# A change to a kernel

A Trainium2 kernel in raw Bass. Each change is traced through the code before it is run; then its result is given, and at the end why.

## The inputs

From the reference program:

~~~python
D_MODEL = 1024
BATCH = 1
SEQ = 256
DEPTH = 2
MEM_LEN = 256
EPS = 1e-6
ROPE_BASE = 10000.0
RET_HEADS = 4
RET_DK = 128
RET_DV = 256
RET_CHUNK = 128
SWA_Q_HEADS = 16
SWA_KV_HEADS = 2
SWA_HD = 64
SWA_WINDOW = 128
MEM_HEADS = 4
MEM_HD = 256
D_FF = 2816
N_BRANCH = 3
RET_QK_W = RET_HEADS * RET_DK
RET_V_W = RET_HEADS * RET_DV
SWA_Q_W = SWA_Q_HEADS * SWA_HD
SWA_KV_W = SWA_KV_HEADS * SWA_HD
MEM_Q_W = MEM_HEADS * MEM_HD
SPLITS = [RET_QK_W, RET_QK_W, RET_V_W, RET_V_W, SWA_Q_W, SWA_KV_W, SWA_KV_W, MEM_Q_W, N_BRANCH * D_MODEL]
IN_W = sum(SPLITS)
SPLIT_POINTS = [sum(SPLITS[:i + 1]) for i in range(len(SPLITS) - 1)]
NEG_INF = -1e30
kernel_name = "hybrid_retention_swa_sink_memory_macaron"
_drawn_inputs = setup_inputs
def setup_inputs(seed: int = 0) -> dict:
    key = jax.random.key(seed)
    ks = jax.random.split(key, 24)
    L, D, F = DEPTH, D_MODEL, D_FF
    def w(k, shape, fan_in):
        return jax.random.normal(k, shape, jnp.float32) * (fan_in ** -0.5)
    def gain(k, shape):
        return 1.0 + 0.02 * jax.random.normal(k, shape, jnp.float32)
    return {
        "x": jax.random.normal(ks[0], (BATCH, SEQ, D), jnp.float32),
        "mem": jax.random.normal(ks[1], (BATCH, MEM_LEN, D), jnp.float32),
        "norm_ffn1": gain(ks[2], (L, D)),
        "ffn1_w1": w(ks[3], (L, D, F), D),
        "ffn1_w3": w(ks[4], (L, D, F), D),
        "ffn1_w2": w(ks[5], (L, F, D), F),
        "norm_mix": gain(ks[6], (L, D)),
        "w_in": w(ks[7], (L, D, IN_W), D),
        "ret_gn": gain(ks[8], (L, RET_V_W)),
        "swa_sinks": 0.5 * jax.random.normal(ks[9], (L, SWA_Q_HEADS), jnp.float32),
        "norm_mem": gain(ks[10], (L, D)),
        "w_mem_kv": w(ks[11], (L, D, 2 * MEM_Q_W), D),
        "w_up_ret": w(ks[12], (L, RET_V_W, D), RET_V_W),
        "w_up_swa": w(ks[13], (L, SWA_Q_W, D), SWA_Q_W),
        "w_up_mem": w(ks[14], (L, MEM_Q_W, D), MEM_Q_W),
        "w_o": w(ks[15], (L, D, D), D),
        "norm_ffn2": gain(ks[16], (L, D)),
        "ffn2_w1": w(ks[17], (L, D, F), D),
        "ffn2_w3": w(ks[18], (L, D, F), D),
        "ffn2_w2": w(ks[19], (L, F, D), F),
        "norm_final": gain(ks[20], (D,)),
    }
def setup_inputs(seed=0):
    import zlib
    import numpy as np
    out = dict(_drawn_inputs(seed))
    spreads = {}
    factors = {'norm_ffn1': 2.939,
     'norm_mix': 2.793,
     'ret_gn': 6.356,
     'swa_sinks': 18.412,
     'norm_mem': 8.0,
     'norm_ffn2': 5.133,
     'norm_final': 8.732}
    for name, (base, spread) in spreads.items():
        noise = np.random.default_rng([zlib.crc32(name.encode()), seed]).standard_normal(out[name].shape)
        drawn = base * np.exp(spread * noise) if base else spread * noise
        out[name] = __import__('jax').numpy.asarray(drawn.astype(out[name].dtype))
    for name, factor in factors.items():
        out[name] = (out[name] * factor).astype(out[name].dtype)
    return out
~~~

## The kernel

This version passes the check below. Parts that the changes do not touch are left out, as marked.

~~~python
from contextlib import ExitStack
import numpy as np
import concourse.bass as bass
from concourse import mybir
F32 = mybir.dt.float32
F32R = mybir.dt.float32r
BF16 = mybir.dt.bfloat16
ACT = mybir.ActivationFunctionType
ALU = mybir.AluOpType
AXX = mybir.AxisListType.X
P = 128
D = 1024
SEQ = 256
MEM = 256
DEPTH = 2
EPS = 1e-6
DFF = 2816
KT = D // P
TT = SEQ // P
BLK = 512
UB = 4
UW = UB * BLK
FC = 256
NCH = DFF // FC
RING = 3
RAW_MORE = 4
PARTS = [slice(0, UW // 2), slice(UW // 2, UW)]
RET_H, RET_DK, RET_DV = 4, 128, 256
SWA_H, SWA_KV, HD, WIN = 16, 2, 64, 128
GRP = 4
NGRP = SWA_H // GRP
MEM_H, MEM_HD = 4, 256
W_IN_AT = {"rq": 0, "rk": 512, "rv": 1024, "rg": 2048, "sq": 3072, "skv": 4096, "mq": 4352, "gl": 5376}
CHUNKS = ["mk0", "sq0", "sq1", "skv", "mk1", "mv0", "mv1", "rq0", "rk0", "rv0", "rv1", "rg0", "rg1",
          "gs0", "gs1", "us0", "us1", "mq0", "mq1", "gr0", "gr1", "ur0", "ur1", "gm0", "gm1", "um0",
          "um1", "wo0", "wo1"]
FFN_UNITS = 3 * NCH
MIX_UNITS = 2 * len(CHUNKS) - 1
NU = 2 * FFN_UNITS + MIX_UNITS
MIX_AT = FFN_UNITS
FFN2_AT = FFN_UNITS + MIX_UNITS
UNITS = [(c, u, u == (c != "skv")) for c in CHUNKS[:-2] for u in range(1 if c == "skv" else 2)]
UNITS += [(c, u, u == 1) for u in range(2) for c in CHUNKS[-2:]]
UNIT_AT = {(c, u): i for i, (c, u, _) in enumerate(UNITS)}
MIX_PAIRS = {"sq": ("sq0", "sq1"), "rk": ("rq0", "rk0"), "rv": ("rv0", "rv1"), "rg": ("rg0", "rg1"),
             "gs": ("gs0", "gs1"), "mq": ("mq0", "mq1"), "gr": ("gr0", "gr1"), "gm": ("gm0", "gm1")}
SCHEDULE = """
mk0.1+xt0 mk1.0+xt1 mk1.1 skv.0 sq1.0 mkt S_sum S_hi S_lo sq0.0 skt sq0.1 sq1.1 mv0.0 sqt rk:5 s0 mv0.1 mv1.0 e0 s1 mv1.1 rk:1 rk:3 e1 pt0 rk:6 mv_out rv0.0 pv0 pt1 rk:7 rk:2 s2 rk:4 rg:5 pv1 rotq rv0.1 rg:1 e2 s3 rv1.0 rg:3 rotk pt2 rg:6 rqt rv1.1 e3 rg:2 rkt pv2 rg:7 mq1.0 rg:4 gs:5 pt3 gs:1 gs:3 rs gs:6 pv3 gs:2 st mq1.1 gs:7 ro re gs:4 us0.0 us0.1 mq0.0 mq0.1 gr:1 us1.0 gr:5 mqt gr:3 us1.1 mkT_in gr:6 rt gr:2 gr:7 ur0.0 ur0.1 gr:4 mv_in gm:5 ms me gm:1 ur1.0 mn gm:3 ur1.1 mpt gm:6 mpv gm:7 gm:2 um0.0 gm:4 um0.1 x_in um1.0 mg0 um1.1 wo0.0 mg1 wo1.0 wo0.1 wo1.1+yt0
""".split()
PAIR_OF, STEPS = {}, []
for _t in SCHEDULE:
    _head, *_inside = _t.split("+")
    if ":" in _head:
        _k, _n = _head.split(":")
        STEPS.append(("prod", 0, _k, int(_n)))
        PAIR_OF |= {_c: (_k, _j) for _j, _c in enumerate(MIX_PAIRS[_k])}
    elif "." in _head:
        _c, _u = _head.split(".")
        STEPS.append(("unit", UNIT_AT[_c, int(_u)], _c, int(_u), _c == "skv" or _u == "1", _inside))
    else:
        STEPS.append(("step", _head))
MIX_ITEMS = [s if s[0] == "prod" else ("mix", s[1]) for s in STEPS if s[0] != "step"]
assert len(SCHEDULE) == len(set(SCHEDULE))
FIRST_MIX, LAST_DOWN = MIX_AT - 1, MIX_AT
PAIRS = {0: list(dict.fromkeys(s[2] for s in STEPS if s[0] == "prod")),
         1: [(2, 3), (4, 5), (6, 7), (8, 9)],
         2: [(2, 3), (5, 6), (7, 8), (9, 10)]}
FFN_ORDER = {(0, 1): """
u0.0 u0.1 u1.0 g0 u1.1 d0 g1 p0:5 p0:1 p0:3 p0:6 d1 p0:2 p0:7 p1:5 p0:4 g3 p1:3 p1:1 g2 d3 p1:6 p1:2 p1:7 p2:5 d2 g5 p1:4 p2:3 p2:1 g4 p2:6 p2:2 d5 p2:7 p3:5 p2:4 p3:3 g7 p3:1 d4 p3:6 d7 p3:7 g6 p3:2 p3:4 d6 u10.0 g9 u10.1 g8 d9 d8 g10 mix d10
""".split(), (0, 2): """
u0.0 u0.1 u1.0 g0 u1.1 d0 p0:5 p0:1 g1 p0:3 p0:6 u4.0 u4.1 p0:7 d1 p0:2 p0:4 p1:5 g4 p1:1 p1:3 g3 d4 p1:6 g2 p1:2 p1:7 p2:5 d3 p1:4 d2 g5 p2:1 g6 p2:3 p2:6 p2:2 d5 p2:7 p3:5 d6 p2:4 g8 p3:3 p3:1 g7 p3:6 p3:2 d8 p3:7 d7 g10 p3:4 d10 g9 d9
""".split(), (1, 1): """
u0.0 u0.1 u1.0 g0 u1.1 d0 g1 p0:5 p0:1 p0:3 p0:6 d1 p0:2 p0:7 p1:5 p0:4 g3 p1:3 p1:1 g2 d3 p1:6 p1:2 p1:7 p2:5 d2 g5 p1:4 p2:3 p2:1 g4 p2:6 p2:2 d5 p2:7 p3:5 p2:4 p3:3 g7 p3:1 d4 p3:6 d7 p3:7 g6 p3:2 p3:4 d6 u10.0 g9 u10.1 g8 d9 d8 g10 mix d10
""".split(), (1, 2): """
u0.0 u0.1 u1.0 g0 u1.1 d0 p0:5 p0:1 g1 p0:3 p0:6 u4.0 u4.1 p0:7 d1 p0:2 p0:4 p1:5 g4 p1:1 p1:3 g3 d4 p1:6 g2 p1:2 p1:7 p2:5 d3 p1:4 d2 g5 p2:1 g6 p2:3 p2:6 p2:2 d5 p2:7 p3:5 d6 p2:4 g8 p3:3 p3:1 g7 p3:6 p3:2 d8 p3:7 d7 g10 p3:4 d10 g9 d9
""".split()}
S_AFTER = {(0, 1): (1, 2, 3), (0, 2): (0, 1, 2), (1, 1): (0, 1, 2), (1, 2): (0, 1, 2)}
WEIGHT = {1: "11", 5: "12", 3: "22", 6: "12", 7: "22", 4: "12", 2: "21"}
SUMS = {5: "11", 6: "22", 7: "12", 4: "21"}
SUM_EARLY = {7: 1}
LAST_USE = {"11": (5, 1), "12": (4,), "21": (2,), "22": (7,)}
ADDED = {(0, 'gm'): (7,), (0, 'gr'): (7,), (0, 'gs'): (7, 4), (0, 'rg'): (6, 7, 4), (0, 'rk'): (7, 4), (1, 0): (7, 4), (1, 1): (6, 7, 4), (1, 2): (7, 4), (1, 3): (6, 7, 4), (2, 0): (6, 7, 4), (2, 1): (6, 7), (2, 2): (6, 7, 4), (2, 3): (6, 7, 4)}
def needs(l, pair, m):
    first = 1 if AT[l][(*pair, 1)] < AT[l][(*pair, 5)] else 5
    if m == first:
        return ("12", "11") if m == 5 else ("11",)
    return {5: ("12",), 3: ("22",), 2: ("21",)}.get(m, ())
def added(pair):
    return ADDED[pair[1:3]]
def ffn_steps(l, f):
    def step(t):
        if t == "mix":
            return "mix", 0
        kind, rest = t[0], t[1:]
        if kind == "p":
            k, n = rest.split(":")
            return "prod", f, int(k), int(n)
        if kind == "u":
            c, h = rest.split(".")
            return "up", f, int(c), int(h)
        return {"g": "gt", "d": "down"}[kind], f, int(rest)
    return [step(t) for t in FFN_ORDER[l, f]]
ITEMS = [[s for s in ffn_steps(l, 1) + MIX_ITEMS + ffn_steps(l, 2) if s[0] != "gt"] for l in range(DEPTH)]
NI = len(ITEMS[0])
AT = [{s: i for i, s in enumerate(items)} for items in ITEMS]
DOWNS = {(l, f): [s[2] for s in ITEMS[l] if s[:2] == ("down", f)] for l in range(DEPTH) for f in (1, 2)}
S_STEPS = {(l, f): [ITEMS[l][AT[l]["up", f, 0, 0] + n] for n in S_AFTER[l, f]] for l in range(DEPTH) for f in (1, 2)}
AFTER_PAIRS = {(l, f): AT[l]["prod", f, len(PAIRS[f]) - 1, 4] for l in range(DEPTH) for f in (1, 2)}
USED = [[sum(s[0] == "up" and s[3] == 0 or s[0] == "down" and s[2] != DOWNS[l, s[1]][-1]
             or s[0] == "mix" and not UNITS[s[1]][2] and UNITS[s[1]][0] != "skv" for s in ITEMS[l][:i + 1])
         for i in range(NI)] for l in range(DEPTH)]
def item_of(o):
    return ITEMS[o // NI][o % NI]
def unit_of(s):
    if s[0] == "mix":
        return FIRST_MIX if s[1] == 0 else MIX_AT + s[1]
    at = 0 if s[1] == 1 else FFN2_AT
    if s[0] == "up":
        return at + s[3] if s[2] == 0 else at + 3 * s[2] - 1 + s[3]
    if s[2] < NCH - 1:
        return at + 4 + 3 * s[2]
    return LAST_DOWN if s[1] == 1 else NU - 1
def quarter_unit(f, k, q):
    if f == 0:
        return MIX_AT + UNIT_AT[MIX_PAIRS[k][int(q[1]) - 1], int(q[0]) - 1]
    return unit_of(("up", f, PAIRS[f][k][int(q[1]) - 1], int(q[0]) - 1))
RAW_B, RAW_Q, RAW_X = (3, 4), (5, 6), 7
X_ITEMS = AT[0]["mix", UNIT_AT["mk1", 0]] + 4, AT[0]["mix", UNIT_AT["wo0", 0]] - 6
def raw_slots(o):
    i = o % NI
    slots = list(range(RING))
    if item_of(o)[0] != "mix" and item_of(o)[1] and i not in EARLY2 and not AFTER_PAIRS[o // NI, 1] < i < NI // 2:
        slots += [*RAW_B, *RAW_Q]
    if PAIRS[0] and X_ITEMS[0] < i < X_ITEMS[1]:
        slots.append(RAW_X)
    return slots
# ... lines 137 to 140 left out
    slot, after, last, pos = [], [[] for _ in range(n)], [-1] * (RING + 1), []
    before = []
# ... lines 143 to 150 left out
        last[s] = o
# ... lines 152 to 199 left out
G_SINK = 5 * KT
NG = G_SINK + SWA_H
DVE_STEPS = 28
X_PARTS = [slice(0, BLK // 2), slice(BLK // 2, BLK), slice(BLK, D)]
SUBS = UW // BLK
EARLY = 2
PIECES = EARLY * SUBS
class Banks:
    def __init__(self):
        self.uses, self.hi, self.at = [0] * 8, [0] * 8, {}
    def add(self, name, bank, n=1, split=False):
        self.at[name] = (bank, self.uses[bank], self.hi[bank])
        self.uses[bank] += n
        self.hi[bank] += n * split
def plan_banks(l):
    banks = Banks()
    def ffn(f):
        for s in ffn_steps(l, f):
            if s[0] == "up" and s[3] == 0:
                for t in range(TT):
                    banks.add(f"up{f}_{s[2]}t{t}", (4 if s[2] else 2) + t)
            elif s[0] == "prod":
                banks.add("p{1}_{2}_{3}".format(*s), {5: 5, 3: 5, 2: 4}.get(s[3], 7))
            elif s[0] == "gt":
                banks.add(f"gt{f}_{s[2]}", 6, split=True)
        for h in range(2):
            for t in range(TT):
                banks.add(f"down{f}_{h}{t}", 2 * h + t)
    def xt(name, bank):
        for j in range(2):
            banks.add(f"{name}_{j}", bank + j, split=True)
# ... lines 231 to 236 left out
    def take(name, n, split=False):
        for j in range(n):
            banks.add(f"{name}_{j}", 4 + turn[0] % 4, split=split)
            turn[0] += 1
# ... lines 241 to 247 left out
    def side_of(name, done):
        nonlocal turned
        if name not in live:
            turned = 1 - turned if 1 - turned not in live.values() else turned
            assert turned not in live.values(), name
            live[name] = turned
        return live.pop(name) if done else live[name]
# ... lines 255 to 272 left out
def build(nc, x_in, mem_in, memt_in, stream, gains_in, gfin_in, rot_in, decay_in, mask_in, ident_in, out):
# ... lines 274 to 278 left out
    with ctx:
        top = [nc.sbuf_base]
        def place(name, shape, dt=F32, at=None):
            size = int(np.prod(shape[1:])) * (2 if dt == BF16 else 4)
            if at is None:
                top[0] = -(-top[0] // 32) * 32
                at, top[0] = top[0], top[0] + size
            return nc.alloc_sbuf_tensor_at(name, shape, dt, offset=at), at
        def new(name, shape, dt=F32, at=None):
            return place(name, shape, dt, at)[0]
        x, x_at = place("x", [P, TT, D])
# ... lines 290 to 299 left out
        S_hi = new("S_hi", [P, 4, UB, P], F32R)
        S_lo = new("S_lo", [P, 4, UB, P], F32R)
# ... lines 302 to 306 left out
        snap = {n: new(f"snap{n}", [P, BLK], at=a_at + 2048 * i) for i, n in enumerate((1, 5, 3))}
        S_sum = new("S_sum", [P, 4, UB, P], at=b_at)
        half = {n: new(f"half{n}", [P, BLK], at=at) for n, at in ((2, a_at + 6144), (6, b_at), (7, b_at + 2048))}
        act_a = new("act_a", [P, TT, FC], at=b_at + 4096)
        act_b = new("act_b", [P, TT, FC], at=b_at + 6144)
        rqT, q_at = place("rqT", [P, RET_H, SEQ])
        rkT, k_at = place("rkT", [P, RET_H, SEQ])
        rot_a = new("rot_a", [P, BLK], at=k_at)
        rot_b = new("rot_b", [P, BLK], at=k_at + 4 * BLK)
# ... lines 316 to 320 left out
        mv = new("mv", [P, TT, D], at=b_at)
        rv, v_at = place("rv", [P, TT, D])
        merged = new("merged", [P, TT, D], at=v_at)
        assert v_at == q_at + 4 * UW
        srg, s_at = place("srg", [P, TT, D])
        w_hi_more = new("w_hi_more", [P, UW], F32R, at=s_at)
        mpT = new("mpT", [P, MEM_H, TT, SEQ], at=s_at)
        mkT_made = new("mkT_made", [P, KT, MEM], at=s_at)
        sqT, sq_at = place("sqT", [P, KT, SEQ])
        gates = new("gates", [P, TT, D], at=sq_at)
        w_lo_more = new("w_lo_more", [P, UW], F32R, at=sq_at)
        skT = new("skT", [P, SWA_KV, SEQ])
        sv = new("sv", [P, TT, P])
        prob, p_at = place("prob", [P, 2, GRP, 3 * WIN])
        mprob = new("mprob", [P, MEM_H, TT, MEM], at=p_at)
        sdec = new("sdec", [P, RET_H, 3 * P], at=p_at)
        act_s = new("act_s", [P, TT, FC], at=p_at)
        act_g = new("act_g", [P, TT, FC], at=p_at + 2048)
        gT_hi = new("gT_hi", [P, 2, SEQ], F32R, at=p_at + 4096)
        gT_lo = new("gT_lo", [P, 2, SEQ], F32R, at=p_at + 6144)
        junk = new("junk", [P, TT, D], BF16, at=p_at + 8192)
        pT, pt_at = place("pT", [P, 3 * GRP, P])
        skd = new("skd", [P, TT, SWA_KV, 2, HD], at=pt_at)
        snap_late = {n: new(f"snap_late{n}", [P, BLK], at=pt_at + 2048 * i) for i, n in enumerate((1, 5, 3))}
        gT2_hi = new("gT2_hi", [P, 2, SEQ], F32R, at=pt_at)
        gT2_lo = new("gT2_lo", [P, 2, SEQ], F32R, at=pt_at + 2048)
        gT = [(gT_hi, gT_lo), (gT2_hi, gT2_lo)]
        rot = new("rot", [P, 2, TT, P])
        decay = new("decay", [P, RET_H, 2 * P])
        mask = new("mask", [P, 2 * WIN])
        ident = new("ident", [P, P])
        gains = new("gains", [P, DEPTH, NG])
        msq = new("msq", [P, TT])
        rstd = new("rstd", [P, TT])
        minus_rstd = new("minus_rstd", [P, TT])
        minus = new("minus", [P, TT])
        msq_end = new("msq_end", [P, 2, TT])
        msq_mem = new("msq_mem", [P, TT])
        rstd_mem = new("rstd_mem", [P, TT])
        msq_r = new("msq_r", [P, 2 * RET_H])
        rstd_r = new("rstd_r", [P, 2 * RET_H])
        eps = new("eps", [P, 2 * RET_H])
        mhalf = new("mhalf", [P, 2 * RET_H])
        smax = new("smax", [P, 2, GRP, 2])
        snm = new("snm", [P, 2, GRP, 2])
        ssink = new("ssink", [P, 2, GRP, 2])
        sexp = new("sexp", [P, 2, GRP, 2])
        ssum = new("ssum", [P, 2, GRP, 2])
        mmax = new("mmax", [P, MEM_H, TT])
# ... lines 370 to 373 left out
        x_kept = nc.dram_tensor("x_kept", (P, UW), F32, kind="Internal").ap()
        mkT_kept = nc.dram_tensor("mkT_kept", (P, UW), F32, kind="Internal").ap()
        mv_kept = nc.dram_tensor("mv_kept", (P, UW), F32, kind="Internal").ap()
        ps = [ctx.enter_context(nc.psum_tensor(f"bank{b}", [P, BLK], F32)) for b in range(8)]
        def sem(name):
            return ctx.enter_context(nc.semaphore(name))
# ... lines 380 to 405 left out
        def full(l, name, c=0):
            b, i, _ = where[l][name]
            return psum_full[b], l * USES[b] + c + (i + 1)
        def room(l, name, c=0):
            b, i, _ = where[l][name]
            return psum_free[b], l * USES[b] + c + (i + 1)
        def out_of(l, name, c=0):
            b, i, _ = where[l][name]
            return psum_free[b], l * USES[b] + c + (i + 2)
        def hi_out(l, name, c=0):
            b, _, j = where[l][name]
            return psum_hi[b], l * HIS[b] + c + (j + 1)
        def used(o):
            l, item = o // NI, item_of(o)
            if item[0] == "prod":
                return full(l, "p{1}_{2}_{3}".format(*item))
            if item[0] == "up" and item[3] == 1:
                return full(l, "up{1}_{2}t1".format(*item))
            if item[0] == "down" and item[2] == DOWNS[l, item[1]][-1]:
                return full(l, f"down{item[1]}_11")
            if item[0] == "mix" and (UNITS[item[1]][2] or UNITS[item[1]][0] == "skv"):
                return full(l, UNITS[item[1]][0] + "t1")
            return unit_used, l * USED[l][-1] + USED[l][o % NI]
        def slots(o):
            s = slot_of[o]
            return (w_hi[:, s], w_lo[:, s]) if s < RING else (w_hi_more[:, :], w_lo_more[:, :])
        def loaded(o):
            l, item = o // NI, item_of(o)
            return raw_of[(l, item[:3], WEIGHT[item[3]]) if item[0] == "prod" else (l, item)]
        def raw_slot(s):
            if s == RAW_X:
                return raw_x[:, :]
            return raw[:, s] if s < RING else raw_b[:, s - RAW_B[0]] if s in RAW_B else raw_q[:, s - RAW_Q[0]]
        def last_read(l, slots, i0, i1):
            return max(until for o, _, s, _, until in loads if s in slots and l * NI + i0 <= o <= l * NI + i1)
        def lo_ready(o, part=1):
            return weights_made, lo_at[o] - 1 + part
        def pair_no(l, f, k):
            return l * (len(PAIRS[1]) + len(PAIRS[2])) + (f - 1) * len(PAIRS[1]) + k
        def sum_ready(l, pair, k):
            if k in added(pair):
                return quarter_added[k], 16 * added_at[l, pair, k]
            return weights_made, sum_at[l, pair, k]
        def made(l, f, k, n):
            order = [s[3] for s in ITEMS[l] if s[:3] == ("prod", f, k) and s[3] in half]
            return act_made, pair_no(l, f, k) * 3 + order.index(n) + 1
        def sums_no(l, f):
            mix = bool(PAIRS[0])
            return (2 + mix) * l + (0, 1 + mix)[f - 1] if f else 3 * l + 1
        QUARTERS = {2: (0, 0), 6: (0, 1), 4: (1, 0), 7: (1, 1)}
        GATED = [k for k in PAIRS[0] if k[0] == "g" or k == "rg"]
        def done_of(l, chunk, t):
            if chunk not in PAIR_OF:
                return out_of(l, f"{chunk}t{t}")
            k, j = PAIR_OF[chunk]
            m = next(v for v in QUARTERS if QUARTERS[v] == (t, j))
            if m == 4 or k not in GATED:
                return out_of(l, f"p0_{k}_{m}")
            order = [s[2:] for s in STEPS if s[0] == "prod" and s[2] in GATED and s[3] in (2, 6, 7)]
            return gated, l * len(order) + order.index((k, m)) + 1
        def bank(name):
            return ps[where[0][name][0]]
        def free(name):
            return psum_free[where[0][name][0]]
        def fullsem(name):
            return psum_full[where[0][name][0]]
        def hisem(name):
            return psum_hi[where[0][name][0]]
        def x_of_layer_before(eng, l, h, t):
            eng.wait_ge(*out_of(l - 1, f"down2_{h}{t}"))
        SPLIT_TO = {"rt": (G_RET, bT_hi, bT_lo), "st": (None, bT_hi, bT_lo), "mpv": (None, bT_hi, bT_lo)}
        block = ctx.enter_context(nc.Block())
        @block.sync
        def _(sp):
            def x_part(n):
                cols = X_PARTS[n]
                sp.dma_start(x[:, :, cols], x_in[:, cols].rearrange("(t p) d -> p t d", p=P)).then_inc(x_loaded[n], 16)
            x_part(0)
            for u in range(EARLY):
# ... lines 485 to 509 left out
        def _(pool):
# ... lines 511 to 514 left out
            pool.wait_ge(pool_step, 3)
            def inv_rms(dst, src, n, done, step):
                pool.tensor_tensor(dst[:, 0:n], src[:, 0:n], eps[:, 0:n], ALU.add).then_inc(pool_step, 1)
                pool.wait_ge(pool_step, step)
                pool.tensor_tensor(dst[:, 0:n], dst[:, 0:n], mhalf[:, 0:n], ALU.pow).then_inc(done, 1)
            def add_quarters(o):
                for l, pair, m, behind in added_after[o]:
                    to = raw_of[l, pair, WEIGHT[m]]
                    pool.wait_ge(raw_loaded[to[0]], 16 * to[1])
                    if behind:
                        pool.wait_ge(weights_made, behind)
                    _, f, k = pair
                    pool.dma_start(raw_slot(to[0]), stream[l * NU + quarter_unit(f, k, SUMS[m])], accum_op=ALU.add)\
                        .then_inc(quarter_added[m], 16)
            def quarters_after(l, i):
                if ITEMS[l][i] == ("down", 2, DOWNS[l, 2][-1]):
                    quarters_after(l, i - 1)
                for o in split_after[l * NI + i]:
                    add_quarters(o)
            PER = 5
            for l in range(DEPTH):
                def at(n):
                    return l * PER + (3 + n)
                def ffn(f):
                    for s in ffn_steps(l, f):
                        if s[0] != "gt" and s != ("down", f, DOWNS[l, f][-2]):
                            quarters_after(l, AT[l][s])
                pool.wait_ge(msq_ready, l * 3 * TT + TT)
                inv_rms(rstd, msq, TT, rstd_ready, at(1))
                if l == 0:
                    for dst, src in ((rot, rot_in), (decay, decay_in), (mask, mask_in)):
                        pool.dma_start(dst[:], src).then_inc(tables_loaded, 16)
                ffn(1)
                pool.wait_ge(mem_msq_ready, l * TT + TT)
# ... lines 549 to 568 left out
        def _(pe):
            for b in range(8):
                pe.nop().then_inc(psum_free[b], 1)
            def warm(n):
                for _ in range(n):
                    nc.tensor.matmul(ps[0][:, :], still[:, 0:P], still[:, :], start=True, stop=True)
# ... lines 575 to 577 left out
            def three_passes(dst, xh, xl, o, cols, first, last, more=False):
                (wh, wl), (a, b) = slots(o), cols
                nc.tensor.matmul(dst, xl, wh[:, a:b], start=first, stop=False, skip_group_check=more)
                nc.tensor.matmul(dst, xh, wh[:, a:b], start=False, stop=False, skip_group_check=more)
                return nc.tensor.matmul(dst, xh, wl[:, a:b], start=False, stop=last, skip_group_check=more)
            def tokens(t):
                return slice(t * P, (t + 1) * P)
            def project(l, i, names, hi, lo, half, inside=None, pairs=None):
                o = l * NI + i
                for t in range(TT):
                    if t == 1 and inside:
                        inside()
                    if half == 0:
                        pe.wait_ge(*room(l, names[t]))
                    for j in range(UB):
                        k = UB * half + j
                        if pairs and t == 0 and j % 2 == 0:
                            pe.wait_ge(*out_of(l, pairs[j // 2]))
# ... lines 596 to 605 left out
            def project_kv(l, i, names):
                o = l * NI + i
                for t in range(TT):
                    pe.wait_ge(*room(l, names[t]))
                    for k in range(KT):
                        if t == 0 and k % UB == 0:
                            pe.wait_ge(*lo_ready(o, k // UB))
                        last = three_passes(bank(names[t])[:, 0:256], hT_hi[:, k, tokens(t)], hT_lo[:, k, tokens(t)],
                                            o, (k * 256, (k + 1) * 256), k == 0, k == KT - 1)
                    last.then_inc(fullsem(names[t]), 1)
            def wait_out(l, names, then, c=0):
                last = {where[0][name][0]: name for name in names}
                for b, name in last.items():
                    if b not in {where[0][t][0] for t in then}:
                        pe.wait_ge(*out_of(l, name, c))
            def transpose_to(l, name, src, k0, tiles=TT, c=0):
                pe.wait_ge(*room(l, name, c))
                for j in range(2):
                    for t in range(tiles):
                        at = (j * tiles + t) * P
                        last = nc.tensor.transpose(bank(name)[:, at:at + P], src(t, k0 + j), ident[:, :])
                last.then_inc(fullsem(name), 1)
            def token_major(buf):
                return lambda t, k: buf[:, t, k * P:(k + 1) * P]
            def x_transposes(l, name, h):
                for j in range(2):
                    transpose_to(l, f"{name}_{j}", token_major(x), UB * h + 2 * j)
            def first_unit():
                names = [f"up1_0t{t}" for t in range(TT)]
                for j in range(UB):
                    if j % 2 == 0:
                        pe.wait_ge(*out_of(0, f"x0_{j // 2}"))
                    pe.wait_ge(first_lo, j + 1)
                    for t in range(TT):
                        if j == 0:
                            pe.wait_ge(*room(0, names[t]))
                        last = three_passes(bank(names[t])[:, :], hT_hi[:, j, tokens(t)], hT_lo[:, j, tokens(t)],
                                            0, (j * BLK, (j + 1) * BLK), j == 0, False)
                    if j == 1:
                        pe.wait_ge(x_loaded[2], 16)
                        x_transposes(0, "x1", 1)
                last.then_inc(unit_used, 1)
            def product(l, f, k, n):
                name, o = f"p{f}_{k}_{n}", l * NI + AT[l]["prod", f, k, n]
                left = {1: (0, 0), 2: (0, 1), 4: (1, 1)}
# ... lines 651 to 653 left out
                elif n == 3:
                    pe.wait_ge(S_lo_split, 2 * sums_no(l, f) + 2)
                for j in range(UB):
                    if j % 2 == 0:
                        pe.wait_ge(*lo_ready(o, j // 2))
                    if n in left:
                        t, h = left[n]
                        xh, xl = (v[:, UB * h + j, tokens(t)] for v in (hT_hi, hT_lo))
                    else:
                        m = {5: 0, 6: 1, 7: 2, 3: 3}[n]
                        xh, xl = (v[:, m, j, :] for v in (S_hi, S_lo))
                    last = three_passes(bank(name)[:, :], xh, xl, o, (j * BLK, (j + 1) * BLK),
                                        n in (1, 2, 5) and j == 0, j == UB - 1, n in (6, 7, 4, 3))
                last.then_inc(fullsem(name), 1)
            def ffn(l, f):
# ... lines 669 to 673 left out
                def half_of_x(l, f, h):
                    for t in range(TT):
                        if f == 1:
                            x_of_layer_before(pe, l, h, t)
                        else:
                            pe.wait_ge(*out_of(l, f"wo1t{t}"))
                    x_transposes(l, "xy"[f - 1] + str(h), h)
                def transpose_g(c):
                    for k, (a, b, *_) in enumerate(PAIRS[f]):
                        if c == a:
                            pe.wait_ge(*made(l, f, k, 2))
                            pe.wait_ge(*out_of(l, f"p{f}_{k}_4"))
                            return transpose_to(l, f"gt{f}_{c}", token_major(act_a), 0)
                        if c == b:
                            pe.wait_ge(*made(l, f, k, 7))
                            return transpose_to(l, f"gt{f}_{c}", token_major(act_b), 0)
                    if c == 0 and (l, f) == (0, 1):
                        pe.wait_ge(x0_copied, 2)
                    for t in range(TT):
                        pe.wait_ge(*out_of(l, f"up{f}_{c}t{t}"))
                    transpose_to(l, f"gt{f}_{c}", token_major(act_g), 0)
                def down(c, parts, inside=None):
                    first, last_chunk, o = c == order[0], c == order[-1], l * NI + AT[l]["down", f, c]
# ... lines 697 to 702 left out
                        if h not in [p[0] for p in parts[:n]]:
                            pe.wait_ge(*lo_ready(o, h))
                        if first:
                            pe.wait_ge(*room(l, name))
                        for j in range(2):
                            i = three_passes(bank(name)[:, :], g_hi[:, j, tokens(t)], g_lo[:, j, tokens(t)],
                                             o, ((2 * h + j) * BLK, (2 * h + j + 1) * BLK),
                                             first and j == 0, last_chunk and j == 1)
                        if last_chunk:
                            i.then_inc(fullsem(name), 1)
                    if not last_chunk:
                        i.then_inc(unit_used, 1)
                for s in ffn_steps(l, f):
                    if s[0] == "up":
                        _, _, c, h = s
                        names = [f"up{f}_{c}t{t}" for t in range(TT)]
                        if c == 0 and h == 0 and f == 1 and l == 0:
                            pe.wait_ge(x_loaded[0], 16)
                            transpose_to(0, "x0_0", token_major(x), 0)
                            warm(3)
                            pe.wait_ge(x_loaded[1], 16)
                            transpose_to(0, "x0_1", token_major(x), 2)
                            warm(3)
                            first_unit()
                        elif c == 0 and h == 0:
                            project(l, AT[l][s], names, hT_hi, hT_lo, 0, inside=lambda: half_of_x(l, f, 1),
                                    pairs=[f"{xy}0_{j}" for j in range(2)])
                        elif c == 0:
                            project(l, AT[l][s], names, hT_hi, hT_lo, 1, pairs=[f"{xy}1_{j}" for j in range(2)])
                            pe.wait_ge(x_copied, 4 * at_f + 2)
                        else:
                            project(l, AT[l][s], names, hT_hi, hT_lo, h)
                    elif s[0] == "prod":
                        product(l, *s[1:])
                    elif s[0] == "gt":
                        if f == 1 or s[2] != order[-1]:
                            transpose_g(s[2])
                    elif s[0] == "mix":
                        pe.wait_ge(memt_lo, l + 1)
                        project(l, AT[l][s], ["mk0t0", "mk0t1"], bT_hi, bT_lo, 0)
# ... lines 743 to 748 left out
            for l in range(DEPTH):
                ffn(l, 1)
                def grp_scores(g):
                    for j in range(4):
                        pe.wait_ge(*room(l, f"s{g}_{j}"))
                    for b in range(2):
                        n = WIN * (b + 1)
                        for i in range(2):
                            for odd in range(2):
                                head, name = GRP * g + 2 * i + odd, f"s{g}_{2 * b + odd}"
                                rows = slice(HD * odd, HD * (odd + 1))
                                last = nc.tensor.matmul(bank(name)[:, i * n:(i + 1) * n], sqT[rows, head // 2, tokens(b)],
                                                        skT[rows, head // (SWA_H // SWA_KV), 0:n], start=True, stop=True)
                                if i == 1:
                                    last.then_inc(fullsem(name), 1)
                def grp_transposes(g):
                    pe.wait_ge(swa_exp, l * NGRP + (g + 1))
                    for j in range(3):
                        name = f"pt{g}_{j}"
                        pe.wait_ge(*room(l, name))
                        for i in range(4):
                            head, col = (i, 0) if j == 0 else (2 * (j - 1) + i // 2, WIN * (1 + i % 2))
                            last = nc.tensor.transpose(bank(name)[:, i * P:(i + 1) * P],
                                                       prob[:, g % 2, head, col:col + P], ident[:, :])
                        last.then_inc(fullsem(name), 1)
# ... lines 774 to 786 left out
                def wait_done(*chunks):
                    for chunk in chunks:
                        for t in range(TT):
                            pe.wait_ge(*done_of(l, chunk, t))
                def step(s):
# ... lines 792 to 800 left out
                    elif s == "sqt":
                        wait_done("sq0", "sq1")
                        for j in range(4):
                            transpose_to(l, f"sqt_{j}", token_major(stB), 2 * j)
# ... lines 805 to 807 left out
                    elif s == "mkt":
                        wait_done("mk0", "mk1")
                        for j in range(4):
                            transpose_to(l, f"mkt_{j}", token_major(stA), 2 * j)
# ... lines 812 to 827 left out
                    elif s == "rs":
                        wait_out(l, [f"{a}_{j}" for a in ("rqt", "rkt") for j in range(2)], ["rs_0"])
                        for h in range(RET_H):
                            name = f"rs_{h}"
# ... lines 832 to 835 left out
                    elif s == "ro":
                        wait_done("rv0", "rv1")
                        for h in range(RET_H):
                            name = f"ro_{h}"
# ... lines 840 to 850 left out
                    elif s == "mqt":
                        wait_done("mq0", "mq1")
                        for j in range(4):
                            transpose_to(l, f"mqt_{j}", token_major(stA), 2 * j)
# ... lines 855 to 924 left out
        def _(act):
            act.dma_start(ident[:], ident_in).then_inc(ident_loaded, 16)
            act.dma_start(gains[:], gains_in).then_inc(gains_loaded, 16)
            act.wait_ge(still_ready, 1)
            nc.scalar.activation(junk[:, 0, 0:1], still[:, 0:1], ACT.Silu)
            def squares(src, dst, done):
                for t in range(TT):
                    nc.scalar.activation(junk[:, t, :], src[:, t, :], ACT.Square, scale=D ** -0.5, accum_out=dst[:, t:t + 1]).then_inc(done, 1)
            def split(o):
                l, item = o // NI, item_of(o)
                s, loads_so_far = loaded(o)
                if item[0] == "prod" and item[3] in SUMS:
                    act.wait_ge(*sum_ready(l, item[:3], item[3]))
                else:
                    act.wait_ge(raw_loaded[s], 16 * loads_so_far)
                if slot_before[o] >= 0:
                    act.wait_ge(*used(slot_before[o]))
                if slot_of[o] == RING and item[1] == 2:
                    act.wait_ge(*full(l, "mg1_1"))
                for part in PARTS:
                    nc.scalar.activation(slots(o)[0][:, part], raw_slot(s)[:, part], ACT.Copy).then_inc(hi_split, 1)
            def splits(l, i):
                if ITEMS[l][i] == ("down", 2, DOWNS[l, 2][-1]):
                    splits(l, i - 1)
                for o in split_after[l * NI + i]:
                    split(o)
            def first_split(j):
                u, cols = j // SUBS, slice(j % SUBS * BLK, (j % SUBS + 1) * BLK)
                act.wait_ge(first_raw[j], 16)
                nc.scalar.activation(w_hi[:, u, cols], raw[:, u, cols], ACT.Copy).then_inc(first_hi, 1)
            def hi_parts(l, name, dst, k0, gain, c=0):
                act.wait_ge(*full(l, name, c))
                if gain is None:
                    nc.scalar.activation(dst[:, k0:k0 + 2, :].rearrange("p k t -> p (k t)"), bank(name)[:, :],
                                         ACT.Copy).then_inc(hisem(name), 1)
                    return
                for j in range(2):
                    k = k0 + j
                    i = nc.scalar.activation(dst[:, k, :], bank(name)[:, j * SEQ:(j + 1) * SEQ], ACT.Copy,
                                             scale=gains[:, l, gain + k:gain + k + 1])
                i.then_inc(hisem(name), 1)
            def copies(l, names, dst, h, gain):
                for j in range(2):
                    name = f"{names}{h}_{j}"
                    act.wait_ge(*out_of(l, name))
                    for i in range(2):
                        k = UB * h + 2 * j + i
                        last = nc.scalar.activation(dst[:, k, :], bank(name)[:, i * SEQ:(i + 1) * SEQ], ACT.Copy,
                                                    scale=gains[:, l, gain + k:gain + k + 1])
                    last.then_inc(x_copied, 1)
            def left_parts(l, f):
                act.wait_ge(S_made, 2 * sums_no(l, f) + 2)
                nc.scalar.activation(S_hi[:, 0], S_sum[:, 0], ACT.Copy).then_inc(S_hi_split, 1)
                nc.scalar.activation(S_hi[:, 1:], S_sum[:, 1:], ACT.Copy).then_inc(S_hi_split, 1)
            silus = [0]
            def ffn(l, f, gain):
                xy, at_f, order = "xy"[f - 1], sums_no(l, f), DOWNS[l, f]
                spare = AFTER_PAIRS[l, f]
                def silu(dst, src, t):
                    nc.scalar.activation(dst, src[:, 0:FC], ACT.Silu, scale=rstd[:, t:t + 1]).then_inc(silu_done, 1)
                def evacuate(s):
                    if s[0] == "up" and s[2:] == (0, 0):
# ... lines 987 to 1075 left out
            for l in range(DEPTH):
                ffn(l, 1, G_FFN1)
                def scaled(dst, chunk, t, scale, func=ACT.Copy, cols=(0, BLK)):
                    name = f"{chunk}t{t}"
                    return nc.scalar.activation(dst, bank(name)[:, cols[0]:cols[1]], func, scale=scale[:, t:t + 1])
# ... lines 1081 to 1114 left out
                def quarter_to(k, m):
                    t, j = QUARTERS[m]
                    buf = {"sq": stB, "rk": stB, "rv": rv, "rg": srg, "mq": stA}.get(k, gates)
                    return t, buf[:, t, j * BLK:(j + 1) * BLK]
# ... lines 1119 to 1140 left out
                def gate(k, n):
                    if k in GATED and n in (2, 6, 7):
                        _, dst = quarter_to(k, n)
                        act.wait_ge(*out_of(l, f"p0_{k}_{n}"))
                        nc.scalar.activation(dst, dst, ACT.Silu if k == "rg" else ACT.Sigmoid).then_inc(gated, 1)
                def copy_out(name, dst):
                    act.wait_ge(*full(l, name))
                    nc.scalar.activation(dst, bank(name)[:, :], ACT.Copy).then_inc(free(name), 1)
                def two(buf, j):
                    return buf[:, 2 * j:2 * j + 2, :].rearrange("p k t -> p (k t)")
# ... lines 1151 to 1258 left out
            def end_square(t, h):
                cols = slice(h * BLK, (h + 1) * BLK)
                x_of_layer_before(act, DEPTH, h, t)
                nc.scalar.activation(junk[:, t, cols], x[:, t, cols], ACT.Square, scale=D ** -0.5,
                                     accum_out=msq_end[:, h, t:t + 1]).then_inc(end_msq[t], 1)
            def final_scale(t, h):
                cols = slice(h * BLK, (h + 1) * BLK)
                act.wait_ge(end_rstd, t + 1)
                act.wait_ge(end_scaled, 2 * t + h + 1)
                nc.scalar.activation(stB[:, t, cols], stB[:, t, cols], ACT.Copy, scale=rstd[:, t:t + 1]).then_inc(act_final, 1)
# ... lines 1269 to 1279 left out
        def _(dve):
            n = [0]
            def end_mean_square(t):
                r = rstd[:, t:t + 1]
                dve.wait_ge(end_msq[t], 2)
                nc.vector.tensor_scalar(r, msq_end[:, 0, t:t + 1], msq_end[:, 1, t:t + 1], EPS, ALU.add, ALU.add).then_inc(end_mean, 1)
            def final_scale(t, h):
                cols = slice(h * BLK, (h + 1) * BLK)
                dve.wait_ge(end_rstd, t + 1)
                dve.wait_ge(end_scaled, 2 * t + h + 1)
                nc.vector.tensor_scalar(stB[:, t, cols], stB[:, t, cols], rstd[:, t:t + 1], None, ALU.mult)\
                    .then_inc(final_ready, 1)
            def split(o):
                (hi, lo), (s, _) = slots(o), loaded(o)
                for pair, m in sums_first[o]:
                    to, plus = (raw_of[o // NI, pair, q] for q in (WEIGHT[m], SUMS[m]))
                    dve.wait_ge(raw_loaded[to[0]], 16 * to[1])
                    dve.wait_ge(raw_loaded[plus[0]], 16 * plus[1])
                    if sum_behind[o // NI, pair, m]:
                        dve.wait_ge(weights_made, sum_behind[o // NI, pair, m])
                    nc.vector.tensor_tensor(raw_slot(to[0]), raw_slot(to[0]), raw_slot(plus[0]), ALU.add).then_inc(weights_made, 1)
                for n, part in enumerate(PARTS):
                    dve.wait_ge(hi_split, 2 * (o - EARLY) + n + 1)
                    nc.vector.tensor_tensor(lo[:, part], raw_slot(s)[:, part], hi[:, part].bitcast(F32), ALU.subtract)\
                        .then_inc(weights_made, 1)
            def splits(l, i):
                if ITEMS[l][i] == ("down", 2, DOWNS[l, 2][-1]):
                    splits(l, i - 1)
                for o in split_after[l * NI + i]:
                    split(o)
            def first_split(j):
                u, cols = j // SUBS, slice(j % SUBS * BLK, (j % SUBS + 1) * BLK)
                dve.wait_ge(first_hi, j + 1)
                nc.vector.tensor_tensor(w_lo[:, u, cols], raw[:, u, cols], w_hi[:, u, cols].bitcast(F32),
                                        ALU.subtract).then_inc(first_lo, 1)
            def lo_parts(l, name, hi, lo, k0, gain, c=0):
                dve.wait_ge(*hi_out(l, name, c))
                if gain is None:
# ... lines 1318 to 1326 left out
                i.then_inc(free(name), 1)
            def left_sums(l, f, src):
                no = sums_no(l, f)
                quarter = lambda t, h: src[:, UB * h:UB * (h + 1), t * P:(t + 1) * P]
                dve.wait_ge(x0_copied, 2)
                dve.wait_ge(x_copied, 4 * no + 2)
                nc.vector.tensor_tensor(S_sum[:, 0], quarter(1, 1), quarter(1, 0), ALU.subtract).then_inc(S_made, 1)
                dve.wait_ge(S_made, 2 * no + 1)
                nc.vector.scalar_tensor_tensor(S_sum[:, 1], S_sum[:, 0], -1.0, quarter(0, 0),
# ... lines 1336 to 1340 left out
            def left_parts(l, f):
                for m, part in enumerate((slice(0, 1), slice(1, 4))):
                    dve.wait_ge(S_hi_split, 2 * sums_no(l, f) + m + 1)
                    nc.vector.tensor_tensor(S_lo[:, part], S_sum[:, part], S_hi[:, part].bitcast(F32), ALU.subtract)\
                        .then_inc(S_lo_split, 1)
            silus = [0]
            def ffn(l, f, gain):
                xy, at_f, order = "xy"[f - 1], sums_no(l, f), DOWNS[l, f]
                def add_down(h, t):
                    nm = f"down{f}_{h}{t}"
                    dve.wait_ge(*full(l, nm))
                    xs = x[:, t, h * BLK:(h + 1) * BLK]
                    nc.vector.scalar_tensor_tensor(xs, bank(nm)[:, :], 0.5, xs, op0=ALU.mult, op1=ALU.add)\
                        .then_inc(free(nm), 1)
                def times(dst, src, gate, t, done):
                    silus[0] += 1
                    dve.wait_ge(silu_done, silus[0])
                    nc.vector.scalar_tensor_tensor(dst, src[:, FC:2 * FC], rstd[:, t:t + 1], gate,
                                                   op0=ALU.mult, op1=ALU.mult).then_inc(done, 1)
# ... lines 1360 to 1437 left out
            for l in range(DEPTH):
                n[0] = 0
                def own(i):
                    n[0] += 1
                    return i.then_inc(dve_step, 1)
                def settled():
                    dve.wait_ge(dve_step, l * DVE_STEPS + n[0])
                ffn(l, 1, G_FFN1)
                dve.wait_ge(tables_loaded, 16 * 3)
                def evacuate(chunk):
# ... lines 1448 to 1451 left out
                    for t in range(TT):
# ... lines 1453 to 1456 left out
                        if kind == "wo":
# ... lines 1458 to 1462 left out
                            continue
                        dve.wait_ge(*done_of(l, {"us": "gs", "ur": "gr", "um": "gm"}[kind] + str(half), t))
                        if kind == "us":
                            nc.vector.tensor_tensor(m, bank(name)[:, :], g, ALU.mult).then_inc(free(name), 1)
# ... lines 1467 to 1490 left out
                def rotate(qk, t):
# ... lines 1492 to 1503 left out
                    settled()
                    nc.vector.tensor_tensor(src, av, bv, ALU.add).then_inc(rotated, 1)
                def step(s):
                    if s in ("rotq", "rotk"):
# ... lines 1508 to 1571 left out
                    elif s == "re":
                        dve.wait_ge(retstd_ready, l + 1)
                        for t in range(TT):
                            for h in range(2):
                                dve.wait_ge(*done_of(l, f"rg{h}", t))
                        for h in range(RET_H):
                            name = f"ro_{h}"
# ... lines 1579 to 1633 left out
def _ffn_units(w1, w3, w2):
    up = np.stack([w1.reshape(KT, P, NCH, FC), w3.reshape(KT, P, NCH, FC)], axis=3)
    up = up.transpose(2, 0, 1, 3, 4).reshape(NCH, 2, UB, P, BLK).transpose(0, 1, 3, 2, 4).reshape(NCH, 2, P, UW)
    down = w2.reshape(NCH, 2, P, 2, BLK).transpose(0, 2, 3, 1, 4).reshape(NCH, P, UW)
    units = list(up[0])
    for c in range(NCH - 1):
        units += [*up[c + 1], down[c]]
    return units + [down[NCH - 1]]
def _mix_units(w_in, w_kv, w_ur, w_us, w_um, w_o):
    units = []
    for c, u, _ in UNITS:
# ... lines 1645 to 1649 left out
        at = int(half) * BLK
# ... lines 1651 to 1677 left out
def kernel(x, mem, norm_ffn1, ffn1_w1, ffn1_w3, ffn1_w2, norm_mix, w_in, ret_gn, swa_sinks, norm_mem, w_mem_kv,
# ... lines 1679 to 1691 left out
    rot, decay, mask, ident = _tables()
# ... lines 1693 to 1699 left out
    args = [nc.dram_tensor(k, v.shape, mybir.dt.from_np(v.dtype), kind="ExternalInput").ap() for k, v in arrays.items()]
    out = nc.dram_tensor("out", (SEQ, D), F32, kind="ExternalOutput").ap()
# ... lines 1702 to 1705 left out
~~~

## The check

Each version is built for the chip and then run in the instruction-level simulator with its race detector on. The run must end, and the outputs must be finite and agree with the reference within bounds. A version can fail by a data race, a semaphore race, a deadlock, NaN or inf, wrong values, a read of memory that it has not written, or a refusal by the build. The simulator fills memory that was never written with NaN and refuses most reads of bytes that still belong to an earlier tile.

## Change 1, to the kernel above

~~~diff
--- before.py
+++ after.py
@@ -348,7 +348,9 @@
         rot = new("rot", [P, 2, TT, P])
         decay = new("decay", [P, RET_H, 2 * P])
         mask = new("mask", [P, 2 * WIN])
-        ident = new("ident", [P, P])
+        ident, id_at = place("ident", [P, P])
+        ident_r = new("ident_r", [P, P], F32R, at=id_at)
+        x_r = new("x_r", [P, TT, D], F32R, at=x_at)
         gains = new("gains", [P, DEPTH, NG])
         msq = new("msq", [P, TT])
         rstd = new("rstd", [P, TT])
@@ -623,13 +625,17 @@
                 for j in range(2):
                     for t in range(tiles):
                         at = (j * tiles + t) * P
-                        last = nc.tensor.transpose(bank(name)[:, at:at + P], src(t, k0 + j), ident[:, :])
+                        if src is X_TR:
+                            last = nc.tensor.transpose(bank(name)[:, at:at + P].bitcast(F32R), src(t, k0 + j), ident_r[:, :])
+                        else:
+                            last = nc.tensor.transpose(bank(name)[:, at:at + P], src(t, k0 + j), ident[:, :])
                 last.then_inc(fullsem(name), 1)
             def token_major(buf):
                 return lambda t, k: buf[:, t, k * P:(k + 1) * P]
+            X_TR = token_major(x_r)
             def x_transposes(l, name, h):
                 for j in range(2):
-                    transpose_to(l, f"{name}_{j}", token_major(x), UB * h + 2 * j)
+                    transpose_to(l, f"{name}_{j}", X_TR, UB * h + 2 * j)
             def first_unit():
                 names = [f"up1_0t{t}" for t in range(TT)]
                 for j in range(UB):
@@ -718,10 +724,10 @@
                         names = [f"up{f}_{c}t{t}" for t in range(TT)]
                         if c == 0 and h == 0 and f == 1 and l == 0:
                             pe.wait_ge(x_loaded[0], 16)
-                            transpose_to(0, "x0_0", token_major(x), 0)
+                            transpose_to(0, "x0_0", X_TR, 0)
                             warm(3)
                             pe.wait_ge(x_loaded[1], 16)
-                            transpose_to(0, "x0_1", token_major(x), 2)
+                            transpose_to(0, "x0_1", X_TR, 2)
                             warm(3)
                             first_unit()
                         elif c == 0 and h == 0:
~~~

### Trace

1. The diff, hunk by hunk.
 - Allocation: `ident` now comes from `place`, which also returns `id_at`. `ident_r` is an F32R tensor [P, P] at `id_at`, and `x_r` is an F32R tensor [P, TT, D] at `x_at`.
 - `transpose_to`: when `src is X_TR`, the output becomes `bank(name)[:, at:at + P].bitcast(F32R)` and the identity becomes `ident_r`. Otherwise the call is the old one.
 - `X_TR = token_major(x_r)` is defined, and `x_transposes` passes it. This touches x0, x1, xt0, xt1, y0 and y1 in both layers.
 - First unit of layer 0: `x0_0` and `x0_1` pass `X_TR`.
 - No semaphore, count or bank plan is altered.

2. Space and addresses. `place` computes `size = prod(shape[1:]) * 4` for every dtype except BF16. `ident` takes 128*4 = 512 bytes at the rounded top, exactly as `new` did, since `new` is `place(...)[0]`. `ident_r` passes `at=id_at`, so `top[0]` does not move. `x_r` is 2*1024*4 = 8192 bytes per partition at `x_at`, and `x` is [P, TT, D] F32, also 8192 bytes. Nothing shifts, and every later tensor keeps its address.

3. Does Python resolve the names? `X_TR` is assigned after `def transpose_to`, in the same PE function. The closure looks it up when called, and the first call is made inside `ffn(l, 1)`, after the assignment. `src is X_TR` compares object identity. `x_transposes` passes the same object, and so do the two direct calls. `token_major(stB)`, `token_major(stA)`, `token_major(act_a)`, `token_major(act_b)` and `token_major(act_g)` make other lambdas, so they stay on the F32 path. `x_at` exists from `x, x_at = place("x", [P, TT, D])`.

4. Index trace for `x0_0`. `k0 = 0`; j=0,t=0 gives `at = 0`, source `x_r[:, 0, 0:128]`; j=0,t=1 gives `at = 128`, source `x_r[:, 1, 0:128]`; j=1,t=0 gives `at = 256`, source `x_r[:, 0, 128:256]`; j=1,t=1 gives `at = 384`, source `x_r[:, 1, 128:256]`. The output is 128 four-byte columns each time, 512 columns in all, one 2 KiB bank. For `x1_1`, h=1 and j=1 give `k0 = 4+2 = 6`, and the last source is columns 896:1024. A bitcast between four-byte types changes no count. The bounds hold.

5. Who writes the bytes of `x_r` before the first read? Nothing writes through that name. Before the first read the bytes are written as `x`, by `sp.dma_start(x[:, :, cols], ...)` with `x_loaded[n]`; `add_down` and the `wo` evacuation write them later. `x0_0` reads columns 0:256 after `pe.wait_ge(x_loaded[0], 16)`, and `X_PARTS[0]` is 0:256. `x0_1` reads 256:512 after `x_loaded[1]`. `x1` reads 512:1024 after `x_loaded[2]`. The waits are unchanged and each covers the full DMA increment.

6. Later trips. In layer 1, f=1, `half_of_x` waits through `x_of_layer_before(pe, l, h, t)`, which is `out_of(0, f"down2_{h}{t}")`. That count is raised by `add_down` after it writes `x[:, t, h half]`. For f=2 the wait is `out_of(l, "wo1t{t}")`. The calls that transpose the first half of x outside `half_of_x` sit in lines left out, but the diff does not remove any wait there. In each FFN the next writers of x follow consumption of the transposed banks, since the down chain depends on the up projections. A faster transpose cannot remove any of these orders, because they are semaphore waits and not timing.

7. Who writes `ident_r`? `act.dma_start(ident[:], ident_in).then_inc(ident_loaded, 16)` writes the bytes. The PE wait on `ident_loaded` is in lines left out before the first transpose. The old first transpose read the same bytes at the same place in the queue, so its wait stands for the new one too.

8. Operand rules. Both inputs are F32R in SBUF, and the output is a four-byte view of PSUM. The Trainium skill on PSUM says a transpose writes the input dtype uncast, so an F32R input with an F32R output agrees; an output left as F32 would have disagreed with the input type. Input, identity and output now share one dtype. Partition starts are all 0. The start is at a multiple of 512 bytes, so alignment holds.

9. Does F32R cost precision? The kernel makes hi parts with `ACT.Copy` into F32R tensors and subtracts `hi.bitcast(F32)` to get lo, so an F32R write by `ACT.Copy` rounds. Here no engine writes `x_r`; its bytes are full F32. The transpose mode moves data, and the skill's word is uncast. If it moves all 32 bits, then `hi_parts` and `lo_parts` see the same x as before. If the PE instead rounded its input, hi and lo would both be made from the rounded x, leaving an error near that of a single pass. The uncast statement closes this for the output side. The treatment of unrounded input bits is not stated by the Trainium skill, so a residue of doubt stays.

10. Could the build refuse F32R operands whose producer wrote F32? Every printed F32R tensor of the older code is written under an F32R name by ACT or DVE. `x_r` and `ident_r` have no writer under their own names. No printed rule asks for one, and alias tensors over shared bytes are used widely, such as `w_hi_more` over `srg`. This is a doubt about unseen builder behaviour and the verdict does not rest on it.

11. Readers of the transposed banks. `hi_parts` and `copies` read `bank(name)` as F32, four bytes wide, after the `full` or `out_of` wait. The transpose still raises `fullsem(name)` on its last instruction. Each bank receives four transposes into disjoint columns, and nothing accumulates over them. The next matmul group in the bank sets `start` on its first matmul, so the written bits left by a transpose do not matter.

12. Weighing. Addresses, indices, waits and counts close. The riskiest access is the read of `x_r`, bytes produced as F32 and passed through the PE as F32R. It is ordered by `pe.wait_ge(x_loaded[0], 16)` and its siblings, and the uncast transpose keeps the values. The remaining risks are a builder demand for rounded F32R producers and a rounding on input. The forecast is a pass, with modest confidence.

Verdict before the run: it passes the check (chance of passing: 50 in 100).

### Result

The version read memory that it had not written, or went out of bounds.

~~~text
RuntimeError: Attempt to read data for sbuf tensor ident_r_115 (id: 72) accessed memory that's potentially conflicting with
  - ident_114 (line 286, 
~~~

## Why change 1 failed

Another version passed the same check. Against the failing version (the hunks that bear on the fault; 2 others are left out):

~~~diff
--- before.py
+++ after.py
@@ -348,9 +348,7 @@
         rot = new("rot", [P, 2, TT, P])
         decay = new("decay", [P, RET_H, 2 * P])
         mask = new("mask", [P, 2 * WIN])
-        ident, id_at = place("ident", [P, P])
-        ident_r = new("ident_r", [P, P], F32R, at=id_at)
-        x_r = new("x_r", [P, TT, D], F32R, at=x_at)
+        ident = new("ident", [P, P])
         gains = new("gains", [P, DEPTH, NG])
         msq = new("msq", [P, TT])
         rstd = new("rstd", [P, TT])
@@ -625,17 +623,13 @@
                 for j in range(2):
                     for t in range(tiles):
                         at = (j * tiles + t) * P
-                        if src is X_TR:
-                            last = nc.tensor.transpose(bank(name)[:, at:at + P].bitcast(F32R), src(t, k0 + j), ident_r[:, :])
-                        else:
-                            last = nc.tensor.transpose(bank(name)[:, at:at + P], src(t, k0 + j), ident[:, :])
+                        last = nc.tensor.transpose(bank(name)[:, at:at + P], src(t, k0 + j), ident[:, :])
                 last.then_inc(fullsem(name), 1)
             def token_major(buf):
                 return lambda t, k: buf[:, t, k * P:(k + 1) * P]
-            X_TR = token_major(x_r)
             def x_transposes(l, name, h):
                 for j in range(2):
-                    transpose_to(l, f"{name}_{j}", X_TR, UB * h + 2 * j)
+                    transpose_to(l, f"{name}_{j}", token_major(x), UB * h + 2 * j)
             def first_unit():
                 names = [f"up1_0t{t}" for t in range(TT)]
                 for j in range(UB):
@@ -724,10 +718,10 @@
                         names = [f"up{f}_{c}t{t}" for t in range(TT)]
                         if c == 0 and h == 0 and f == 1 and l == 0:
                             pe.wait_ge(x_loaded[0], 16)
-                            transpose_to(0, "x0_0", X_TR, 0)
+                            transpose_to(0, "x0_0", token_major(x), 0)
                             warm(3)
                             pe.wait_ge(x_loaded[1], 16)
-                            transpose_to(0, "x0_1", X_TR, 2)
+                            transpose_to(0, "x0_1", token_major(x), 2)
                             warm(3)
                             first_unit()
                         elif c == 0 and h == 0:
~~~

The message names a read through `ident_r` of memory also held by `ident`. `ident_r = new("ident_r", [P, P], F32R, at=id_at)` makes a second tensor on the same 512 bytes per partition. The only printed writer of those bytes is `act.dma_start(ident[:], ident_in)`, under the name `ident`. The first printed transpose that `ffn` issues for layer 0, `transpose_to(0, "x0_0", X_TR, 0)`, passes `ident_r[:, :]` to the PE, so that is likely the refused read.

The rule comes from the stated check and the message: most reads of bytes that still belong to another tensor are refused, whatever their addresses and order. `x_r` over `x` has the same shape: its bytes are loaded by `sp.dma_start(x[:, :, cols], ...)`. The message does not name it, and whether it would be refused too was not run.

The passing version drops both alias tensors and goes back to `token_major(x)` and `ident[:, :]`. That removes the foreign-name read entirely, and the F32R transpose with it, so the refusal is cured rather than hidden.

On a chip the two names are one address with the intended bytes, so this naming fault harms nothing; only the checker objects. Whether a float32r transpose of unrounded values keeps every bit is a separate matter, not run, and the Trainium skill's PSUM page says only that transposes write the input dtype uncast.

The trace in hindsight. Steps 7 and 10 held the fault and let it go; step 5 reasoned alike about `x_r`. Step 5 says of `x_r` that "Nothing writes through that name", then closes on the `x_loaded` waits. Step 7 carries the old wait over because the old transpose "read the same bytes at the same place in the queue". Both assumed that address and order suffice, although the check also refuses most reads of bytes that still belong to an earlier tile.

Step 10 states that both names have no writer, then says "No printed rule asks for one", which that same check contradicts. It frames the doubt as F32R rounding, not ownership. Step 12 repeats this: it lists only a builder demand for rounded producers and a rounding on input as remaining risks, and calls the read of `x_r` the riskiest, while the message names `ident_r`. Its precedent, `w_hi_more` over `srg`, is of another kind: `split` writes `slots(o)[0][:, part]` under that name before the PE reads it.

The printed code also shows how it rereads one tensor as another dtype: `hi[:, part].bitcast(F32)`, a view that keeps its owner. The space, index and semaphore counts of steps 2, 4 and 6 hold. The rounding doubt of step 9 does not arise in the passing version, which transposes `x` as F32.

To carry over. When a change adds a second tensor at an existing offset only to change the dtype, look for a write under the new name before its first read; without one this simulator refuses most such reads, even when waits and addresses are right.
